# A change to a kernel

A Trainium2 kernel in raw Bass. Each change is traced through the code before it is run; then its result is given, and at the end why.

## The inputs

From the reference program:

~~~python
D_MODEL = 1024
BATCH = 1
SEQ = 256
DEPTH = 2
N_A_LAYERS = DEPTH // 2
N_B_LAYERS = DEPTH - N_A_LAYERS
N_SUBLAYERS = 3
GLA_HEADS = 4
GLA_DK = D_MODEL // 2 // GLA_HEADS
GLA_DV = D_MODEL // GLA_HEADS
GLA_GATE_RANK = 16
GLA_TAU = 16.0
GLA_CHUNK = 64
MLA_HEADS = 8
QK_NOPE = 128
QK_ROPE = 64
V_HEAD = 128
KV_LORA = 256
Q_LORA = 384
ROPE_THETA = 10000.0
Q_BLOCK = 128
D_FF = 2816
EPS = 1e-6
MAX_POS_OFFSET = 1024
N_MIXERS = 2
N_CONV_LAYERS = (DEPTH + N_MIXERS - 1) // N_MIXERS
N_ATTN_LAYERS = DEPTH // N_MIXERS
CONV_WIDTH = 3
ATT_HEADS = 8
ATT_HEAD_DIM = D_MODEL // (2 * ATT_HEADS)
PEER_HEADS = 8
PEER_KEYS = 128
PEER_N_EXPERTS = PEER_KEYS * PEER_KEYS
PEER_TOPK = 16
PEER_QK_DIM = 256
PEER_HALF = PEER_QK_DIM // 2
PEER_CHUNK = 128
DEEPNORM_ALPHA = (2.0 * DEPTH) ** 0.25
DEEPNORM_BETA = (8.0 * DEPTH) ** -0.25
LN_EPS = 1e-5
_drawn_inputs = setup_inputs
def setup_inputs(seed=0):
    out = dict(first_inputs(seed))
    for name, value in second_inputs(seed + 1).items():
        if name != "x":
            out[name + "_2"] = value
    return out
def setup_inputs(seed=0):
    import zlib
    import numpy as np
    out = dict(_drawn_inputs(seed))
    spreads = {}
    factors = {'kv_cond_b': 6.726, 'mla_g_q': 3.668, 'attn_subln_g_2': 22.784}
    for name, (base, spread) in spreads.items():
        noise = np.random.default_rng([zlib.crc32(name.encode()), seed]).standard_normal(out[name].shape)
        drawn = base * np.exp(spread * noise) if base else spread * noise
        out[name] = __import__('jax').numpy.asarray(drawn.astype(out[name].dtype))
    for name, factor in factors.items():
        out[name] = (out[name] * factor).astype(out[name].dtype)
    return out
~~~

## The kernel

This version passes the check below. Parts that the changes do not touch are left out, as marked.

~~~python
from contextlib import ExitStack
import numpy as np
import concourse.bass as bass
from concourse import mybir
F32 = mybir.dt.float32
I32 = mybir.dt.int32
U32 = mybir.dt.uint32
ALU = mybir.AluOpType
ACT = mybir.ActivationFunctionType
AX = mybir.AxisListType.X
P = 128
T = 256
TB = T // P
D = 1024
KD = D // P
HALF = 512
FF = 2816
FT = FF // P
# ... lines 19 to 22 left out
MH, NOPE, ROPE, VH, KVL, QL = 8, 128, 64, 128, 256, 384
THETA = 10000.0
AH, ADH = 8, 64
# ... lines 26 to 33 left out
MRING = 2
PAIRS = 8
# ... lines 36 to 42 stand in the diff
TURN_UNIT = (12, 15, 16, 17)
# ... lines 44 to 51 left out
class Turn:
    def __init__(self):
        self.n = 0
    def next(self, k=1):
        self.n += k
        return self.n
class Stage:
    def __init__(self, n, kind, which, unit, load, mod):
        self.n, self.kind, self.which = n, kind, which
        self.u, self.w, self.m = unit, load, mod
        self.mods = 2 * MOD_ROWS.get(kind, 3)
def plan(upto):
    stages, u, w, m = [], 0, 0, 0
    for n, (kind, which) in enumerate(STAGES[:upto]):
# ... lines 66 to 71 left out
    stages = plan(upto)
    with ExitStack() as ctx:
        _program(nc, ctx, a, out, stages)
def _program(nc, ctx, a, out, stages):
    def sb(name, shape, dt=F32):
        return ctx.enter_context(nc.sbuf_tensor(name, shape, dt))
    def sem(name):
        return ctx.enter_context(nc.semaphore(name))
    ring = sb("ring", [P, RING, 4096])
    mring = sb("mring", [P, MRING, 4, HALF])
    macc = sb("macc", [P, 2, HALF])
    brow = sb("brow", [P, 2, HALF])
    M = sb("M", [P, 2, 3, D])
    x = sb("x", [P, TB, D])
    h = sb("h", [P, TB, D])
    hT = sb("hT", [P, KD, T])
    arena = sb("arena", [P, ARENA])
    ident = sb("ident", [P, P])
    ones = sb("ones", [P, P])
    cvec = sb("cvec", [P, 2, KD])
    cact = sb("cact", [P, 2, KD])
# ... lines 93 to 114 left out
    actT = view(0, FT, T)
# ... lines 116 to 145 left out
    c_gb, c_gc, c_z = view(0, KD, T), view(2048, KD, T), view(4096, KD, T + 2)
    c_w = view(6288, 24)
    M_at = arena[:, 6400:9472].rearrange("p (v n) -> p v n", v=3)
    M_p1 = arena[:, 9472:12544].rearrange("p (v n) -> p v n", v=3)
# ... lines 150 to 161 left out
    p_diag = sb("p_diag", [P, PAIRS, P])
    gains = sb("gains", [P, KVL + QL + 2 * ADH])
# ... lines 164 to 170 left out
    s_e = gains[:, 320:384].rearrange("p (s n) -> p s n", s=2)
    s_sum = gains[:, 384:386]
# ... lines 173 to 180 stand in the diff
    psW = [ctx.enter_context(nc.psum_tensor(f"psW{i}", [P, HALF], F32)) for i in range(3)]
    psM = ctx.enter_context(nc.psum_tensor("psM", [P, HALF], F32))
# ... lines 183 to 185 left out
    m_loaded = [sem(f"m_loaded{i}") for i in range(MRING)]
    m_used = sem("m_used")
    b_loaded = [sem(f"b_loaded{i}") for i in range(2)]
    g_loaded = [sem(f"g_loaded{i}") for i in range(2)]
    ln_loaded = sem("ln_loaded")
    conv_ln_loaded = sem("conv_ln_loaded")
# ... lines 192 to 196 left out
    m_reduced = sem("m_reduced")
    m_stored = sem("m_stored")
    unit_full = sem("unit_full")
    unit_stored = sem("unit_stored")
    x_ready = sem("x_ready")
    h_ready = sem("h_ready")
# ... lines 203 to 205 left out
    cact_ready = sem("cact_ready")
# ... lines 207 to 213 left out
    pool_step = sem("pool_step")
# ... lines 215 to 225 stand in the diff
    d_stored = sem("d_stored")
# ... lines 227 to 238 left out
    diag_ready = sem("diag_ready")
# ... lines 240 to 245 stand in the diff
        return pair(s)[:, 0:D]
# ... lines 247 to 250 left out
    def slot(i, k, n):
        return ring[:, i % RING, 0:k * n].rearrange("p (k n) -> p k n", k=k)
# ... lines 253 to 302 left out
    landed, so_far = [], [0] * RING
# ... lines 304 to 307 left out
    def x_count(n):
        return TB * (1 + sum(s.kind != "kv" for s in stages[:n]))
    def h_count(n):
        return TB * sum(2 if s.kind == "gla" else 1 for s in stages[:n])
# ... lines 312 to 316 left out
    def output_done(eng, st, b):
        if b == 0:
            eng.wait_ge(first_ready, sum(s.kind != "kv" for s in stages[:st.n + 1]))
        else:
            eng.wait_ge(w_used, outputs[st.w + LOADS[st.kind] - 1])
    def mod_source(st):
# ... lines 323 to 325 left out
        if n < 7:
            layer, s = (0, n) if n < 3 else (1, n - 4)
            return (a["cond_w"][layer][:, 3 * D * s:3 * D * (s + 1)],
# ... lines 329 to 356 stand in the diff
    def first_row(n):
        return ring[:, n, 0:8 * HALF].rearrange("p (k n) -> p k n", k=8)
    def first_weights(eng, n):
        w = mod_source(stages[0])[0].rearrange("(p k) n -> p k n", p=P)
        eng.dma_start(first_row(n), w[:, :, HALF * n:HALF * (n + 1)]).then_inc(first_loaded[n], 16)
# ... lines 362 to 401 stand in the diff
        def fill(i):
            if i >= RING:
                slot_free(sp, i - RING)
            for d, s in loads[i][0]:
                sp.dma_start(d, s).then_inc(w_loaded[i % RING], 16)
        for i, name in enumerate(("c", "c_2")):
            sp.dma_start(cvec[:, i, :], a[name].rearrange("o (p k) -> p (o k)", p=P)).then_inc(c_loaded, 16)
        first_weights(sp, 1)
        first_weights(sp, 2)
        sp.dma_start(x[:], a["x"].rearrange("o (b p) n -> p (o b) n", p=P)).then_inc(x_loaded, 16)
# ... lines 412 to 425 left out
        sp.dma_start(cw24[:], a["conv_w_2"].rearrange("o w (k p) -> (o w k) p", p=P)).then_inc(misc_loaded, 16)
        def keys(which):
            sp.dma_start(t_sk, a["peer_sub_keys_2"][which].rearrange("s n d -> n s d")).then_inc(keys_loaded, 16)
        sp.wait_ge(first_used, 1)
        fill(1)
        for i in (2, 3):
            sp.wait_ge(first_summed, i - 1)
            fill(i)
        for st in stages:
            for j in range(RING if st.n == 0 else 0, LOADS[st.kind]):
                fill(st.w + j)
# ... lines 437 to 449 stand in the diff
                bb, cc = divmod(n - 2, CHUNKS)
                if CHUNK_UNIT[cc] is None:
                    sp.wait_ge(o_used, 4 * bb + cc - 11)
                else:
                    sp.wait_ge(a_full, FIRST_UNITS + BLOCK_UNITS * bb + CHUNK_UNIT[cc] + 1)
# ... lines 455 to 461 stand in the diff
                    sp.wait_ge(x_done, 2 * b + 1)
                    norm_rows(sp, 9, ln_loaded)
                if c == 18:
                    sp.wait_ge(x_done, 2 * b + 2)
                    norm_rows(sp, 8 if b == 0 else 10, ln_loaded)
                chunk(b, c)
                if b == 0 and c == 1:
                    sp.wait_ge(a_full, KEYS_UNIT + 1)
# ... lines 470 to 476 left out
        rows = a["peer_uv_2"].rearrange("l e n -> (l e) n")
# ... lines 478 to 490 left out
    def _(pool):
        chain = Turn()
        def link(ins):
            ins.then_inc(pool_step, 1)
# ... lines 495 to 501 stand in the diff
        pool.memset(ones[:], 1.0)
        pool.memset(eps6, EPS)
        pool.memset(eps5, LN_EPS)
        link(pool.affine_select(out=ident[:], in_=ident[:], compare_op=ALU.not_equal, fill=1.0, base=0,
                                pattern=[[-1, P]], channel_multiplier=1))
        link(pool.memset(tri[:], 1.0))
        link(pool.affine_select(out=tri[:], in_=tri[:], compare_op=ALU.is_ge, fill=0.0, base=0,
                                pattern=[[1, P]], channel_multiplier=-1))
# ... lines 510 to 512 left out
        link(pool.affine_select(out=dist[:], in_=dist[:], compare_op=ALU.is_ge, fill=-NEG, base=P,
# ... lines 514 to 555 stand in the diff
        t_h, t_att, t_turned = Turn(), Turn(), Turn()
# ... lines 557 to 561 left out
            pe.wait_ge(unit_stored, u + 1)
# ... lines 563 to 584 stand in the diff
                for i in range(MRING):
# ... lines 586 to 588 left out
                    ins.then_inc(m_used, 1)
# ... lines 590 to 594 left out
            else:
                pe.wait_ge(first_summed, n - 1)
                pe.matmul(psM[:], ones[:], macc[:, n % 2, :], start=True, stop=False)
# ... lines 598 to 606 stand in the diff
# ... lines 607 to 632 left out
        def by_weights(u, w, rhs, kd, tiles, c0=0):
            for t in range(0, tiles, 2):
                ps = open_unit(u)
                for j in range(2):
                    for k in range(kd):
                        ins = pe.matmul(ps[:, j * T:(j + 1) * T], w[:, k, c0 + (t + j) * P:c0 + (t + j + 1) * P],
                                        rhs[:, k, :], start=(k == 0), stop=(k == kd - 1))
                ins.then_inc(unit_full, 1)
                u += 1
            return u
        def by_tokens(u, w, lhs, kd, n):
# ... lines 644 to 650 stand in the diff
                for f in range(2):
# ... lines 652 to 659 stand in the diff
                for b in range(TB):
# ... lines 661 to 670 stand in the diff
                        arrived(i + k // 4)
                    ins = rows_of(k, b)
                    if b == 0 and k == kt - 1:
# ... lines 674 to 679 stand in the diff
            w = slot(st.w, KD, HALF)
            for b in range(TB):
# ... lines 682 to 688 stand in the diff
                w = slot(i, KD, HALF)
                for c in range(2):
                    ps = open_unit(u)
                    for part in range(2):
                        for k in range(KD):
                            ins = pe.matmul(ps[:, part * T:(part + 1) * T],
                                            w[:, k, part * 256 + c * P:part * 256 + (c + 1) * P], hT[:, k, :],
# ... lines 696 to 706 stand in the diff
# ... lines 707 to 718 left out
            for j in range(4):
# ... lines 720 to 724 left out
                if j == 0:
                    have(st.u + 5)
                    for b in range(TB):
                        ps = open_unit(u)
# ... lines 729 to 735 stand in the diff
# ... lines 736 to 742 left out
# ... lines 743 to 749 stand in the diff
# ... lines 750 to 773 left out
            for b in range(TB):
                for g in range(2):
# ... lines 776 to 788 left out
# ... lines 789 to 795 stand in the diff
            u = st.u
            arrived(i)
            for b in range(TB):
                u = turn_block(u, b)
# ... lines 800 to 806 stand in the diff
                    pe.transpose(ps[:, j * P:(j + 1) * P], kv_c[:, b, j * P:(j + 1) * P], ident[:])
# ... lines 808 to 819 stand in the diff
            arrived(i)
            for b in range(TB):
# ... lines 822 to 828 stand in the diff
# ... lines 829 to 832 left out
# ... lines 833 to 842 stand in the diff
# ... lines 843 to 877 left out
            for s, (b, g) in enumerate(steps):
# ... lines 879 to 881 left out
                turn(u, s, b)
# ... lines 883 to 889 stand in the diff
# ... lines 890 to 894 left out
            u = block_by_weights(u, slot(i, KD, HALF), 0)
# ... lines 896 to 908 stand in the diff
# ... lines 909 to 916 left out
        def turn_a(src, b):
            pe.wait_ge(h_ready, t_h.next())
# ... lines 919 to 1140 left out
        for st in stages[:-1]:
# ... lines 1142 to 1144 left out
    def _(act):
        t_step, t_in, t_var = Turn(), Turn(), Turn()
        def link(ins):
            ins.then_inc(act_step, 1)
            act.wait_ge(act_step, t_step.next())
# ... lines 1150 to 1209 left out
        def store_a(dst, src, scale=1.0):
# ... lines 1211 to 1388 left out
        def x_roots(st, b):
            if st.n < 7:
                act.wait_ge(x_ready, x_count(st.n) - TB + b + 1)
# ... lines 1392 to 1397 left out
        for st in stages[:-1]:
            table[st.kind](st)
# ... lines 1400 to 1407 stand in the diff
        tail()
    @block.vector
    def _(dve):
        t_step, t_act, t_root = Turn(), Turn(), Turn()
        def link(ins):
            ins.then_inc(dve_step, 1)
            dve.wait_ge(dve_step, t_step.next())
# ... lines 1415 to 1417 left out
        def store(u, dst, src):
            full(u)
            dve.tensor_copy(dst, src).then_inc(unit_stored, 1)
# ... lines 1421 to 1473 stand in the diff
                u = store(u, hT[:, 4 * g:4 * g + 4, b * P:(b + 1) * P], ps)
            return u
        def store_turned(u):
            for b in range(TB):
# ... lines 1478 to 1484 stand in the diff
                link(dve.reciprocal(roots[:, b:b + 1], roots[:, b:b + 1]))
                link(dve.scalar_tensor_tensor(h[:, b, :], x[:, b, :], roots[:, b:b + 1], M[:, par, 1, :],
                                              ALU.mult, ALU.mult))
            else:
                dve.wait_ge(x_ready, x_count(st.n) - TB + b + 1)
                link(dve.tensor_tensor(h[:, b, :], x[:, b, :], M[:, par, 1, :], ALU.mult))
# ... lines 1491 to 1497 stand in the diff
                link(dve.scalar_tensor_tensor(h[:, b, :], psF[:, b, :], roots[:, b:b + 1], M[:, par, 2, :],
                                              ALU.mult, ALU.mult))
                dve.tensor_tensor(x[:, b, :], x[:, b, :], h[:, b, :], ALU.add).then_inc(x_ready, 1)
# ... lines 1501 to 1503 left out
            normalise(b, 0).then_inc(x_ready, 1)
# ... lines 1505 to 1510 left out
        def normalise(b, loaded):
# ... lines 1512 to 1517 left out
            else:
                dve.wait_ge(conv_ln_loaded, 32)
            link(dve.tensor_tensor(x[:, b, :], x[:, b, :], ln[:, 0, :], ALU.mult))
            return dve.tensor_tensor(x[:, b, :], x[:, b, :], ln[:, 1, :], ALU.add)
        def ffn(st):
            u = st.u + 2
            sgb = sg.rearrange("p s (c t) -> p s c t", c=2)
            for b in range(TB):
                if b:
                    u = store_block(u, 1)
                ps = full(u)[:, T:2 * T].rearrange("p (c t) -> p c t", c=2)
# ... lines 1529 to 1553 stand in the diff
# ... lines 1554 to 1556 left out
            for j in range(4):
                dst = g_v if j < 2 else g_r
# ... lines 1559 to 1563 left out
                if j == 1:
                    for b in range(TB):
                        from_act()
                        link(dve.scalar_tensor_tensor(g_la[:, b, :], g_la[:, b, :], 0.0, g_tmp[:, b, :],
# ... lines 1568 to 1580 stand in the diff
# ... lines 1581 to 1609 left out
            for b in range(TB):
# ... lines 1611 to 1613 left out
                                                   ALU.mult, ALU.mult)
# ... lines 1615 to 1621 stand in the diff
            y1, y2 = dst[:, :, 0:ROPE // 2], dst[:, :, ROPE // 2:ROPE]
# ... lines 1623 to 1628 left out
        def kv(st):
# ... lines 1630 to 1636 left out
            for b in range(TB):
# ... lines 1638 to 1641 left out
# ... lines 1642 to 1662 stand in the diff
            for b in range(TB):
# ... lines 1664 to 1670 stand in the diff
                dve.scalar_tensor_tensor(m_c[:, b, :], m_c[:, b, :], stats[:, b:b + 1], g_ql,
                                         ALU.mult, ALU.mult).then_inc(yT_ready, 1)
            for b in range(TB):
# ... lines 1674 to 1680 stand in the diff
            for b in range(TB):
                raw = m_t[:, 2 * b:2 * b + 2, :].rearrange("p a (h c) -> p (a h) c", c=ROPE)
# ... lines 1683 to 1689 stand in the diff
                n = (s // 4 + 1) * P
# ... lines 1691 to 1693 left out
                dve.scalar_tensor_tensor(p, ps[:, :, 0:n], (NOPE + ROPE) ** -0.5,
                                         m_mask[:, 2 * P - n:].unsqueeze(1).to_broadcast([P, 2, n]),
                                         ALU.mult, ALU.add).then_inc(unit_stored, 1)
# ... lines 1697 to 1701 left out
            for s in range(8):
# ... lines 1703 to 1712 left out
                dst = m_pT[:, s % 2].rearrange("p (h k) t -> p h k t", h=2)[:, :, 0:b + 1, :]
# ... lines 1714 to 1720 stand in the diff
            u = store(u, c_w, psW[u % 3][:, 0:24])
            for b in range(TB):
# ... lines 1723 to 1729 stand in the diff
# ... lines 1730 to 1732 left out
                    else:
                        full(u)
# ... lines 1735 to 1741 stand in the diff
# ... lines 1742 to 1744 left out
                    else:
# ... lines 1746 to 1752 stand in the diff
# ... lines 1753 to 1896 left out
        def tail():
            beside = [first_choices(), attend(0), attend(1), finish_first()]
# ... lines 1899 to 1908 left out
        d_units = Turn()
# ... lines 1910 to 1916 stand in the diff
            dve.wait_ge(first_loaded[n], 16)
            w, acc = first_row(n), macc[:, n % 2, :]
            link(dve.tensor_scalar(acc, w[:, 0, :], cact[:, 0, 0:1], None, ALU.mult))
            for k in range(1, KD):
                ins = dve.scalar_tensor_tensor(acc, w[:, k, :], cact[:, 0, k:k + 1], acc, ALU.mult, ALU.add)
# ... lines 1922 to 1930 stand in the diff
        prepare(stages[0], 1)
# ... lines 1932 to 1958 left out
        for st in stages[:-1]:
# ... lines 1960 to 1994 left out
~~~

## The check

Each version is built for the chip and then run in the instruction-level simulator with its race detector on. The run must end, and the outputs must be finite and agree with the reference within bounds. A version can fail by a data race, a semaphore race, a deadlock, NaN or inf, wrong values, a read of memory that it has not written, or a refusal by the build. The simulator fills memory that was never written with NaN and refuses most reads of bytes that still belong to an earlier tile.

## Change 1, to the kernel above

~~~diff
--- before.py
+++ after.py
@@ -36,7 +36,7 @@
 GROUP = 2
 STEPS = NSLOT // GROUP
 CHUNKS = 24
-FAR = 12
+CONV_HALVES, CONV_ROWS = (2, 4, 4, 4, 0, 0), (0, 1, 2, 2, 2, 0)
 KEYS_UNIT, LAST_QUERY, SCORE_UNIT = 2, (7, 10, 14, 18), ((4, 11, 15, 19), (9, 13, 17, 20))
 FIRST_UNITS, BLOCK_UNITS = 21, 35
 CHUNK_UNIT = (2, 3, 4, 5, 6, 7, 8, 9, 10, 11, 13, 14, None, None, None, None, 23, 24, 25, 27, 28, 30, 31, 33)
@@ -173,8 +173,6 @@
     s_g = gout[:].rearrange("p (b n) -> p b n", b=TB)
     s_idx = lamt[:].bitcast(U32)
     s_oh = macc[:, 0, :].rearrange("p (n k) -> p n k", k=PK)
-    far_w = h[:].rearrange("p b (k n) -> p b k n", k=2)
-    far_acc = p_diag[:].rearrange("p s t -> p (s t)").rearrange("p (r n) -> p r n", r=2)
     invf = sb("invf", [P, ROPE // 2])
     cw24 = sb("cw24", [24, P])
     psF = ctx.enter_context(nc.psum_tensor("psF", [P, TB, D], F32))
@@ -215,11 +213,6 @@
     state_ready = sem("state_ready")
     idx_ready = sem("idx_ready")
     first_used = sem("first_used")
-    far_loaded = [sem(f"far_loaded{i}") for i in range(2)]
-    far_bias_loaded = sem("far_bias_loaded")
-    far_used = sem("far_used")
-    far_reduced = sem("far_reduced")
-    far_stored = sem("far_stored")
     a_full = sem("a_full")
     a_stored = sem("a_stored")
     d_full = sem("d_full")
@@ -240,6 +233,7 @@
     stored = sem("stored")
     last = stages[-1]
     ffn3, conv7, peer8 = stages[6:9]
+    attn9, peer10 = Stage(9, "attn", 0, 0, 0, 0), Stage(10, "peer", 1, 0, 0, 0)
     def pair(s):
         return ring[:, (s // 2 + peer8.w) % RING, (s % 2) * 2 * D:(s % 2 + 1) * 2 * D]
     def row_u(s):
@@ -329,28 +323,26 @@
                     a["cond_b"][layer][3 * D * s:3 * D * (s + 1)], 0)
         i, m = divmod(n - 7, 2)
         return a["ada_w_2"][i, m], a["ada_b_2"][i, m], 1
-    pieces = [(st, j) for st in stages for j in range(st.mods)]
-    def early(st):
-        return 4 if st.kind in ("ffn", "peer") else st.mods
-    def hooked(st, q, of):
-        turn = list(range(st.m + early(st), st.m + st.mods))
-        if st.n + 1 < len(stages):
-            nx = stages[st.n + 1]
-            if st is conv7:
-                turn = list(range(nx.m + 4, nx.m + 6))
-            else:
-                turn += range(nx.m, nx.m + early(nx))
-            if st is ffn3:
-                turn += range(peer8.m, peer8.m + 4)
-        return turn[len(turn) * max(q - 1, 0) // of:len(turn) * q // of]
-    def half(n):
-        return 2 * (n - 3)
+    def rows_of(n, lo, hi):
+        st = (stages + [attn9, peer10])[n]
+        return [(st, j) for j in range(lo, hi)]
+    beside = {0: rows_of(0, 4, 6) + rows_of(1, 0, 6) + rows_of(2, 0, 4),
+              2: rows_of(2, 4, 6) + rows_of(3, 0, 4) + rows_of(4, 0, 4),
+              4: rows_of(4, 4, 6) + rows_of(5, 0, 6) + rows_of(6, 0, 4),
+              6: rows_of(6, 4, 6) + rows_of(7, 0, 6) + rows_of(8, 0, 4) + rows_of(9, 0, 6),
+              7: rows_of(8, 4, 6) + rows_of(10, 0, 6)}
+    pieces = [row for n in (0, 2, 4, 6, 7) for row in beside[n]]
+    def first_piece(st):
+        return sum(len(rows) for n, rows in beside.items() if n < st.n)
+    def halves_done(st, unit):
+        rate = 3 if st is ffn3 else 2
+        return min(2 * len(beside[st.n]), max(unit - 1, 0) * rate // 2)
+    def row_at(st, unit):
+        return sum(2 * r + 2 <= halves_done(st, unit - 2) for r in range(len(beside[st.n])))
     def have_weights(eng, i):
         eng.wait_ge(m_loaded[i % MRING], 16 * (i // MRING + 1))
-    def have_bias(eng, n):
-        eng.wait_ge(b_loaded[n % 2], 16 * ((n - 4) // 2 + 1))
     def modulation_weights(eng, i):
-        st, j = pieces[i // 2 + 3 if i >= 2 else 0]
+        st, j = pieces[i // 2 - 1] if i >= 2 else (stages[0], 0)
         w = mod_source(st)[0].rearrange("(p k) n -> p k n", p=P)
         q = i % 2
         eng.dma_start(mring[:, i % MRING], w[:, 4 * q:4 * q + 4, HALF * j:HALF * (j + 1)]).then_inc(m_loaded[i % MRING], 16)
@@ -362,40 +354,30 @@
     def bias_row(eng, n):
         st, j = pieces[n]
         b = mod_source(st)[1].rearrange("(o n) -> o n", o=1)
+        if n >= 2:
+            eng.wait_ge(m_used, 2 * n)
         eng.dma_start(brow[0:1, n % 2, :], b[:, HALF * j:HALF * (j + 1)])\
             .then_inc(b_loaded[n % 2], 16)
-    def far_source(r):
-        m, j = divmod(r, 6)
-        return a["ada_w_2"][1, m].rearrange("(p k) n -> p k n", p=P)[:, :, HALF * j:HALF * (j + 1)]
-    def far_row(r):
-        m, j = divmod(r, 6)
-        return (M_p1 if m else M_at)[:, j // 2, (j % 2) * HALF:(j % 2 + 1) * HALF]
-    def far_quarters(eng, r):
-        for q in range(4):
-            n = 4 * r + q
-            if n >= 2:
-                eng.wait_ge(far_used, n - 1)
-            eng.dma_start(far_w[:, n % 2], far_source(r)[:, 2 * q:2 * q + 2, :]).then_inc(far_loaded[n % 2], 16)
+    def row_target(st, j):
+        m = (M_at, M_p1)[st.n - 9] if st.n >= 9 else M[:, st.n % 2]
+        return m[:, j // 2, (j % 2) * HALF:(j % 2 + 1) * HALF]
     def norm_rows(eng, n, landed):
         i, m = divmod(n - 7, 2)
         for j, name in enumerate(("ln_g_2", "ln_b_2")):
             eng.dma_start(ln[:, j, :], a[name][i, m:m + 1, :].to_broadcast([P, D])).then_inc(landed, 16)
-    def gains(eng, st):
+    def gain(eng, st, kind):
         par = st.n % 2
         if st.n >= 2:
-            eng.wait_ge(x_ready, x_count(st.n - 1))
-            if stages[st.n - 2].kind == "kv":
-                eng.wait_ge(h_ready, h_count(st.n - 1))
-        if st.n >= 7:
-            norm_rows(eng, st.n, conv_ln_loaded)
-        elif st.kind == "kv":
-            eng.dma_start(M[:, par, 1, :], a["kv_g_in"].rearrange("(o n) -> o n", o=1).to_broadcast([P, D]))\
-                .then_inc(g_loaded[par], 32)
+            if kind == 1:
+                eng.wait_ge(h_ready, h_count(st.n - 2) + TB)
+            else:
+                eng.wait_ge(x_ready, x_count(st.n - 1))
+        if st.kind == "kv":
+            g = a["kv_g_in"].rearrange("(o n) -> o n", o=1)
         else:
             layer, s = (0, st.n) if st.n < 3 else (1, st.n - 4)
-            for j in range(2):
-                eng.dma_start(M[:, par, 1 + j, :], a["norm_g"][layer, s, j:j + 1, :].to_broadcast([P, D]))\
-                    .then_inc(g_loaded[par], 16)
+            g = a["norm_g"][layer, s, kind - 1:kind, :]
+        eng.dma_start(M[:, par, kind, :], g.to_broadcast([P, D])).then_inc(g_loaded[par], 32 if st.kind == "kv" else 16)
     block = ctx.enter_context(nc.Block())
     @block.sync
     def _(sp):
@@ -437,13 +419,6 @@
                 if st is peer8 and j == 1:
                     sp.wait_ge(yT_ready, 7)
                     keys(0)
-                if st is ffn3 and j == 3:
-                    sp.wait_ge(x_ready, x_count(6))
-                    for m, dst in ((0, M_at), (1, M_p1)):
-                        b = a["ada_b_2"][1, m].rearrange("(o n) -> o n", o=1)
-                        sp.dma_start(dst.rearrange("p v n -> p (v n)"), b.to_broadcast([P, 3 * D])).then_inc(far_bias_loaded, 16)
-                if st is ffn3 and j >= 4 and j - 4 < FAR:
-                    far_quarters(sp, j - 4)
         def chunk(b, c):
             n = CHUNKS * b + c
             if n >= 2:
@@ -455,7 +430,7 @@
             sp.dma_start(mring[:, n % 2].rearrange("p k n -> p (k n)"), a["tail_w_2"][c]).then_inc(chunk_loaded[n % 2], 16)
         sp.wait_ge(x_ready, x_count(8))
         norm_rows(sp, 8, ln_loaded)
-        sp.wait_ge(m_used, half(len(pieces)))
+        sp.wait_ge(m_used, 2 * len(pieces) + 2)
         for b in range(TB):
             for c in range(CHUNKS):
                 if c == 6:
@@ -495,7 +470,8 @@
             pool.wait_ge(pool_step, chain.next())
         for i in range(MRING):
             modulation_weights(pool, i)
-        gains(pool, stages[0])
+        gain(pool, stages[0], 1)
+        gain(pool, stages[0], 2)
         pool.dma_start(arena[0:1, 12544:14592], mod_source(stages[0])[1].rearrange("(o n) -> o n", o=1)[:, 0:4 * HALF])\
             .then_inc(first_bias_loaded, 16)
         link(pool.memset(ident[:], 0.0))
@@ -514,42 +490,16 @@
                                 pattern=[[-1, 2 * P]], channel_multiplier=1))
         link(pool.iota(p_iota.bitcast(I32), [[1, PK]], base=0, channel_multiplier=0))
         pool.tensor_copy(p_iota, p_iota.bitcast(I32)).then_inc(const_ready, 1)
-        def load(i):
-            pool.wait_ge(m_used, i - MRING + 1)
-            modulation_weights(pool, i)
-        def modulation(st):
-            for j in range(0 if st.n else 4, st.mods):
-                n = st.m + j
-                if n >= 6:
-                    pool.wait_ge(m_reduced, n - 1)
-                bias_row(pool, n)
-                acc = macc[:, n % 2, :]
-                for q in range(2):
-                    i = half(n) + q
-                    have_weights(pool, i)
-                    w, c = mring[:, i % MRING], cact[:, int(st.n >= 7), 4 * q:4 * q + 4]
-                    link(pool.tensor_tensor(w, w, c.unsqueeze(2).to_broadcast([P, 4, HALF]), ALU.mult))
-                    link(pool.tensor_tensor(w[:, 0:2], w[:, 0:2], w[:, 2:4], ALU.add))
-                    if q:
-                        link(pool.tensor_tensor(acc, acc, w[:, 0, :], ALU.add))
-                        link(pool.tensor_tensor(acc, acc, w[:, 1, :], ALU.add))
-                        have_bias(pool, n)
-                        ins = pool.tensor_tensor(acc[0:1], acc[0:1], brow[0:1, n % 2, :], ALU.add)
-                    else:
-                        if n < 6:
-                            pool.wait_ge(m_reduced, n - 1)
-                        ins = pool.tensor_tensor(acc, w[:, 0, :], w[:, 1, :], ALU.add)
-                    ins.then_inc(m_used, 1)
-                    pool.wait_ge(m_used, i + 1)
-                    if i + MRING < half(len(pieces)):
-                        load(i + MRING)
-                if j == 1 and st.n and st is not peer8:
-                    gains(pool, st)
-        pool.wait_ge(cact_ready, 1)
-        for i in range(MRING, 2 * MRING):
-            load(i)
-        for st in stages:
-            modulation(st)
+        for n, (st, j) in enumerate(pieces):
+            if st.n < 7 and st.n and j in (2, 4):
+                gain(pool, st, j // 2)
+            if st is conv7 and j == 0:
+                pool.wait_ge(x_ready, x_count(6))
+                norm_rows(pool, 7, conv_ln_loaded)
+            bias_row(pool, n)
+            for i in (2 * n + 2, 2 * n + 3):
+                pool.wait_ge(m_used, i - MRING + 1)
+                modulation_weights(pool, i)
         pool_gathers(pool)
     @block.tensor
     def _(pe):
@@ -563,22 +513,18 @@
         def arrived(i):
             pe.wait_ge(w_loaded[i % RING], landed[i])
         rows_taken = Turn()
-        far_taken = Turn()
         def row_bank():
             if rows_taken.n:
                 pe.wait_ge(m_stored, rows_taken.n)
-            if far_taken.n:
-                pe.wait_ge(far_stored, far_taken.n)
-        def sum_row(n):
+        def sum_row():
+            n = rows_taken.n - 4
             row_bank()
-            pe.wait_ge(m_used, half(n) + 2)
+            pe.wait_ge(m_used, 2 * n + 4)
             pe.matmul(psM[:], ones[:], macc[:, n % 2, :], start=True, stop=True).then_inc(m_reduced, 1)
             rows_taken.next()
-        def far_sum(r):
-            row_bank()
-            pe.wait_ge(far_used, 4 * r + 4)
-            pe.matmul(psM[:], ones[:], far_acc[:, r % 2, :], start=True, stop=True).then_inc(far_reduced, 1)
-            far_taken.next()
+        def sums_at(st, unit):
+            for _ in range(row_at(st, unit) - row_at(st, unit - 1)):
+                sum_row()
         def first_modulation(n):
             row_bank()
             if n == 0:
@@ -598,9 +544,6 @@
             pe.wait_ge(first_bias_loaded, 16)
             pe.matmul(psM[:], ones[0:1, :], first_bias[:, n, :], start=False, stop=True).then_inc(m_reduced, 1)
             rows_taken.next()
-        def hook(st, q, of):
-            for n in hooked(st, q, of):
-                sum_row(n)
         def turn_block(u, b):
             pe.wait_ge(h_ready, t_h.next())
             for g in range(2):
@@ -644,7 +587,7 @@
             for b in range(TB):
                 u = block_by_tokens(u, w, lhs, kd, n, b)
             return u
-        def project(st, i, lhs, kt, of):
+        def project(st, i, lhs, kt):
             tail = 4 * ((kt - 1) // 4 - 1)
             def rows_of(k, b):
                 w = slot(i + k // 4, 4, D)
@@ -652,8 +595,6 @@
                     ins = pe.matmul(psF[:, b, f * HALF:(f + 1) * HALF], lhs[:, k, b * P:(b + 1) * P],
                                     w[:, k % 4, f * HALF:(f + 1) * HALF], start=(k == 0), stop=(k == kt - 1))
                 return ins
-            if tail == 0:
-                hook(st, of, of)
             for k in range(tail):
                 if k % 4 == 0:
                     arrived(i + k // 4)
@@ -661,10 +602,14 @@
                     ins = rows_of(k, b)
                 if k % 4 == 3:
                     ins.then_inc(w_used, 1)
-                if k == 3:
-                    hook(st, of, of)
-                if st is ffn3 and k in (3, 7, 11):
-                    far_sum(9 + k // 4)
+                if k % 4 == 3:
+                    late = rows_taken.n - 4 - first_piece(st)
+                    if k == 3:
+                        late = row_at(st, FT + 1) - late
+                    else:
+                        late = min(1, len(beside[st.n]) - late)
+                    for _ in range(late):
+                        sum_row()
             for b in range(TB):
                 for k in range(tail, kt):
                     if b == 0 and k % 4 == 0:
@@ -674,6 +619,9 @@
                         ins.then_inc(first_ready, 1)
                     if b == 1 and (k % 4 == 3 or k == kt - 1):
                         ins.then_inc(w_used, 1)
+                if b == 0 and st is conv7:
+                    while rows_taken.n - 4 < len(pieces):
+                        sum_row()
         def ffn(st):
             u = st.u
             arrived(st.w)
@@ -682,7 +630,6 @@
                 u = turn_block(u, b)
                 have(u - 1)
                 u = block_by_weights(u, w, b)
-            hook(st, 0, 11)
             for s in range(1, 11):
                 i = st.w + s
                 arrived(i)
@@ -696,11 +643,9 @@
                                             start=(k == 0), stop=(k == KD - 1))
                     ins.then_inc(unit_full, 1)
                     u += 1
-                hook(st, s, 11)
-                if st is ffn3 and s >= 2:
-                    far_sum(s - 2)
+                    sums_at(st, 2 * s + c)
             have(u - 1)
-            project(st, st.w + 11, actT, FT, 11)
+            project(st, st.w + 11, actT, FT)
         def gla(st):
             i = st.w
             u = turn_block(st.u, 0)
@@ -729,7 +674,6 @@
                         pe.matmul(ps[:], g_low[0:GRANK, b * P:(b + 1) * P], g_wup[0:GRANK, :], start=True, stop=False)
                         pe.matmul(ps[:], ones[0:1, :], brs, start=False, stop=True).then_inc(unit_full, 1)
                         u += 1
-                hook(st, j, 6)
             pe.wait_ge(state_ready, 1)
             for g in range(2):
                 ps = open_unit(u)
@@ -743,7 +687,6 @@
             for j in range(2):
                 arrived(i + 5 + j)
                 u = by_weights(u, slot(i + 5 + j, KD, HALF), hT, KD, 4)
-                hook(st, 4 + j, 6)
             pe.wait_ge(state_ready, 2)
             for b in range(TB):
                 ps = open_unit(u)
@@ -789,7 +732,7 @@
                     u += 1
             u = transposes(u)
             have(u - 1)
-            project(st, i + 7, hT, KD, 6)
+            project(st, i + 7, hT, KD)
             assert u == st.u + UNITS["gla"]
         def kv(st):
             i = st.w
@@ -800,7 +743,6 @@
                 have(u - 1)
                 u = block_by_tokens(u, slot(i, KD, KVL + ROPE), hT, KD, KVL + ROPE, b)
             for b in range(TB):
-                hook(st, b, TB + 1)
                 pe.wait_ge(yT_ready, t_turned.next())
                 ps = open_unit(u)
                 for j in range(2):
@@ -808,12 +750,10 @@
                 pe.transpose(ps[:, 2 * P:3 * P], kv_r[:, b, :], ident[:]).then_inc(unit_full, 1)
                 u += 1
             have(u - 1)
-            hook(st, TB, TB + 1)
             for j in range(2):
                 arrived(i + 1 + j)
                 u = by_weights(u, slot_kv(i + 1 + j, 0), kv_cT, 2, 4)
                 u = by_tokens(u, slot_kv(i + 1 + j, 1), kv_cT, 2, HALF)
-            hook(st, TB + 1, TB + 1)
         def mla(st):
             i = st.w
             u = st.u
@@ -822,7 +762,6 @@
                 u = turn_block(u, b)
                 have(u - 1)
                 u = block_by_tokens(u, slot(i, KD, QL), hT, KD, QL, b)
-            hook(st, 0, 3)
             for b in range(TB):
                 pe.wait_ge(yT_ready, t_turned.next())
                 ps = open_unit(u)
@@ -833,10 +772,8 @@
             have(u - 1)
             arrived(i + 1)
             u = by_weights(u, slot(i + 1, 3, D), m_cT, 3, 8)
-            hook(st, 1, 3)
             arrived(i + 2)
             u = by_tokens(u, slot(i + 2, 3, 512), m_cT, 3, 512)
-            hook(st, 2, 3)
             for b in range(TB):
                 pe.wait_ge(yT_ready, t_turned.next())
                 ps = open_unit(u)
@@ -883,7 +820,7 @@
                 value(u + 1, s, b, g)
                 u += 2
             have(u - 1)
-            project(st, i + 3, hT, KD, 3)
+            project(st, i + 3, hT, KD)
         def conv(st):
             i = st.w
             u = turn_block(st.u, 0)
@@ -896,13 +833,14 @@
             u = turn_block(u, 1)
             have(u - 1)
             u = block_by_weights(u, slot(i, KD, HALF), 1)
-            hook(st, 0, 6)
             for j in range(1, 6):
                 arrived(i + j)
-                u = by_weights(u, slot(i + j, KD, HALF), hT, KD, 4)
-                hook(st, j, 6)
+                for c in range(2):
+                    u = by_weights(u, slot(i + j, KD, HALF), hT, KD, 2, 2 * c * P)
+                    if CONV_ROWS[j] > c:
+                        sum_row()
             pe.wait_ge(yT_ready, t_turned.next())
-            project(st, i + 6, c_gc, KD, 6)
+            project(st, i + 6, c_gc, KD)
         a_units, d_units = Turn(), Turn()
         def open_a():
             if a_units.n >= 2:
@@ -1400,8 +1338,6 @@
             for b in range(TB):
                 if st.kind not in ("kv", "conv"):
                     output_done(act, st, b)
-                    if st is ffn3:
-                        act.wait_ge(far_used, 4 * FAR)
                     root_mean_square(st, psF[:, b, :], b)
                 if st.n < 6:
                     x_roots(stages[st.n + 1], b)
@@ -1421,53 +1357,47 @@
             return u + 1
         def from_act(k=1):
             dve.wait_ge(act_result_ready, t_act.next(k))
-        def store_row(st, j):
-            dve.wait_ge(m_reduced, st.m + j + 1)
-            kind, half = divmod(j, 2)
-            dst = M[:, st.n % 2, kind, half * HALF:(half + 1) * HALF]
+        rows_taken, halves_taken = Turn(), Turn()
+        def half_step():
+            i = halves_taken.n + 2
+            n, q = divmod(halves_taken.n, 2)
+            st = pieces[n][0]
+            if q == 0:
+                dve.wait_ge(m_reduced, n + 3)
+            have_weights(dve, i)
+            acc = macc[:, n % 2, :]
+            for k in range(4):
+                w, c = mring[:, i % MRING, k, :], cact[:, int(st.n >= 7), 4 * q + k:4 * q + k + 1]
+                if q == k == 0:
+                    ins = dve.tensor_scalar(acc, w, c, None, ALU.mult)
+                else:
+                    ins = dve.scalar_tensor_tensor(acc, w, c, acc, ALU.mult, ALU.add)
+                if k < 3 or q:
+                    link(ins)
+            if q:
+                dve.wait_ge(b_loaded[n % 2], 16 * (n // 2 + 1))
+                ins = dve.tensor_tensor(acc[0:1], acc[0:1], brow[0:1, n % 2, :], ALU.add)
+            ins.then_inc(m_used, 1)
+            dve.wait_ge(m_used, i + 1)
+            halves_taken.next()
+        def store_row():
+            n = rows_taken.n
+            st, j = pieces[n - 4] if n >= 4 else (stages[0], n)
+            dve.wait_ge(m_reduced, n + 1)
+            kind, dst = j // 2, row_target(st, j)
             if kind == 0:
                 ins = dve.tensor_copy(dst, psM[:])
             elif st.n >= 7:
                 ins = dve.tensor_scalar(dst, psM[:], 1.0, None, ALU.add)
             else:
-                dve.wait_ge(g_loaded[st.n % 2], 32 * (st.n // 2 + 1))
+                dve.wait_ge(g_loaded[st.n % 2], 32 * (st.n // 2) + (32 if st.kind == "kv" else 16 * kind))
                 if kind == 1:
                     ins = dve.scalar_tensor_tensor(dst, psM[:], 1.0, dst, ALU.add, ALU.mult)
                 else:
                     ins = dve.scalar_tensor_tensor(dst, psM[:], 0.5 if st.kind == "ffn" else 1.0, dst,
                                                    ALU.mult, ALU.mult)
             ins.then_inc(m_stored, 1)
-        def hook(st, q, of):
-            for n in hooked(st, q, of):
-                store_row(*pieces[n])
-        def far_half(n):
-            r = n // 2
-            if n % 2 == 0 and r >= 2:
-                dve.wait_ge(far_reduced, r - 1)
-            for q in (2 * (n % 2), 2 * (n % 2) + 1):
-                k = 4 * r + q
-                dve.wait_ge(far_loaded[k % 2], 16 * (k // 2 + 1))
-                for j in range(2):
-                    w, acc = far_w[:, k % 2, j, :], far_acc[:, r % 2, :]
-                    c = cact[:, 1, 2 * q + j:2 * q + j + 1]
-                    if q == j == 0:
-                        link(dve.tensor_scalar(acc, w, c, None, ALU.mult))
-                    else:
-                        ins = dve.scalar_tensor_tensor(acc, w, c, acc, ALU.mult, ALU.add)
-                        if j == 0:
-                            link(ins)
-                ins.then_inc(far_used, 1)
-                dve.wait_ge(far_used, k + 1)
-        def far_store(r):
-            dve.wait_ge(far_reduced, r + 1)
-            if r == 0:
-                dve.wait_ge(far_bias_loaded, 32)
-            dst = far_row(r)
-            if r % 6 < 2:
-                ins = dve.tensor_tensor(dst, dst, psM[:], ALU.add)
-            else:
-                ins = dve.scalar_tensor_tensor(dst, psM[:], 1.0, dst, ALU.add, ALU.add)
-            ins.then_inc(far_stored, 1)
+            rows_taken.next()
         def store_block(u, b):
             for g in range(2):
                 ps = psW[u % 3][:].rearrange("p (j t) -> p j t", j=4)
@@ -1478,7 +1408,7 @@
                 u = store_block(u, b)
             return u
         def prepare(st, b):
-            dve.wait_ge(m_stored, st.m + early(st))
+            dve.wait_ge(m_stored, 4 if st.n == 0 else 5 + pieces.index((st, 3)))
             par = st.n % 2
             if st.n < 7:
                 dve.wait_ge(root_ready, t_root.next())
@@ -1491,7 +1421,7 @@
             dve.tensor_tensor(h[:, b, :], h[:, b, :], M[:, par, 0, :], ALU.add).then_inc(h_ready, 1)
         def finish(st, b):
             par = st.n % 2
-            dve.wait_ge(m_stored, st.m + st.mods)
+            dve.wait_ge(m_stored, 5 + pieces.index((st, 5)))
             if st.n < 7:
                 dve.wait_ge(root_ready, t_root.next())
                 link(dve.reciprocal(roots[:, b:b + 1], roots[:, b:b + 1]))
@@ -1529,25 +1459,21 @@
                 dve.wait_ge(gate_ready, t_gate.next())
                 dve.tensor_tensor(actT[:, 0:2, b * P:(b + 1) * P], sgb[:, b], ps, ALU.mult).then_inc(unit_stored, 1)
                 u += 1
-            hook(st, 0, 11)
             for j in range(2, FT):
                 ps = full(u)
                 dve.wait_ge(gate_ready, t_gate.next())
                 dve.tensor_tensor(actT[:, j, :], sg[:, j % 2, :], ps[:, T:2 * T], ALU.mult).then_inc(unit_stored, 1)
                 u += 1
-                if st is ffn3:
-                    far_half(j - 2)
-                if j % 2:
-                    hook(st, j // 2, 11)
-                    if st is ffn3 and j >= 5:
-                        far_store((j - 5) // 2)
-            hook(st, 11, 11)
-            if st is ffn3:
-                far_store(9)
-                for r in (10, 11):
-                    far_half(2 * r)
-                    far_half(2 * r + 1)
-                    far_store(r)
+                for _ in range(halves_done(st, j) - halves_done(st, j - 1)):
+                    half_step()
+                for _ in range(row_at(st, j) - row_at(st, j - 1)):
+                    store_row()
+            while rows_taken.n - 4 - first_piece(st) < row_at(st, FT + 1):
+                store_row()
+            while rows_taken.n - 4 - first_piece(st) < len(beside[st.n]):
+                half_step()
+                half_step()
+                store_row()
         def gla(st):
             dve.memset(g_att, 0.0)
             u = st.u + 2
@@ -1568,13 +1494,11 @@
                                                       ALU.min, ALU.subtract))
                         ins = dve.tensor_scalar(g_la[:, b, :], g_la[:, b, :], 1.0 / GTAU, None, ALU.mult)
                     ins.then_inc(state_ready, 1)
-                hook(st, j, 6)
             for g in range(2):
                 u = store(u, g_b[:, 2 * g:2 * g + 2, :], psW[u % 3][:].rearrange("p (a b) -> p a b", a=2))
             for j, dst in enumerate((g_q, g_k)):
                 for g in range(2):
                     u = store(u, dst[:, 2 * g:2 * g + 2, :], psW[u % 3][:].rearrange("p (a b) -> p a b", a=2))
-                hook(st, 4 + j, 6)
             from_act(4)
             dve.wait_ge(unit_stored, u)
             dec = stats[:, 16:32].rearrange("p (a b) -> p a b", a=GH)
@@ -1615,7 +1539,6 @@
                 link(ins)
                 dve.tensor_tensor(h[:, b, :], h[:, b, :], g_r[:, b, :], ALU.mult).then_inc(h_ready, 1)
             u = store_turned(u)
-            hook(st, 6, 6)
         def rotate(dst, src, b, heads, tmp):
             cs = [rope[:, i, b, :].unsqueeze(1).to_broadcast([P, heads, ROPE // 2]) for i in range(2)]
             x1, x2 = src[:, :, 0:ROPE // 2], src[:, :, ROPE // 2:ROPE]
@@ -1642,21 +1565,18 @@
                 tmp = view(2048, 2, 1, ROPE // 2)
                 link(rotate(kv_r[:, b:b + 1, 0:ROPE], kv_raw[:, b:b + 1, KVL:], b, 1, tmp))
                 dve.tensor_copy(kv_r[:, b, ROPE:], kv_r[:, b, 0:ROPE]).then_inc(yT_ready, 1)
-                hook(st, b, TB + 1)
             for b in range(TB):
                 ps = full(u)
                 dve.tensor_copy(kv_cT[:, :, b * P:(b + 1) * P], ps[:, 0:2 * P].rearrange("p (a b) -> p a b", a=2))
                 dve.tensor_copy(krT[0:ROPE, 0, b * P:(b + 1) * P], ps[0:ROPE, 2 * P:3 * P])
                 dve.tensor_copy(krT[ROPE:, 1, b * P:(b + 1) * P], ps[ROPE:, 2 * P:3 * P]).then_inc(unit_stored, 1)
                 u += 1
-            hook(st, TB, TB + 1)
             for j in range(2):
                 for g in range(2):
                     u = store(u, knT[:, 4 * j + 2 * g:4 * j + 2 * g + 2, :],
                               psW[u % 3][:].rearrange("p (a b) -> p a b", a=2))
                 for b in range(TB):
                     u = store(u, vmla[:, b, j * HALF:(j + 1) * HALF], psW[u % 3][:])
-            hook(st, TB + 1, TB + 1)
         def mla(st):
             dve.tensor_scalar(m_mask, dist[:], 1e30, NEG, ALU.is_ge, ALU.mult)
             u = st.u + 2
@@ -1664,7 +1584,6 @@
                 if b:
                     u = store_block(u, 1)
                 u = store(u, m_c[:, b, :], psW[u % 3][:, 0:QL])
-            hook(st, 0, 3)
             for b in range(TB):
                 from_act()
                 link(dve.reciprocal(stats[:, b:b + 1], stats[:, b:b + 1]))
@@ -1674,7 +1593,6 @@
                 u = store(u, m_cT[:, :, b * P:(b + 1) * P], psW[u % 3][:, 0:QL].rearrange("p (a b) -> p a b", a=3))
             for g in range(4):
                 u = store(u, m_qnT[:, 2 * g:2 * g + 2, :], psW[u % 3][:].rearrange("p (a b) -> p a b", a=2))
-            hook(st, 1, 3)
             for b in range(TB):
                 u = store(u, m_t[:, 2 * b:2 * b + 2, :], psW[u % 3][:].rearrange("p (a b) -> p a b", a=2))
             dve.wait_ge(unit_stored, u)
@@ -1683,7 +1601,6 @@
                 dst = m_qr[:, b, :].rearrange("p (h c) -> p h c", c=ROPE)
                 tmp = h[:, b, 0:512].rearrange("p (a h c) -> p a h c", a=2, h=MH)
                 rotate(dst, raw, b, MH, tmp).then_inc(yT_ready, 1)
-            hook(st, 2, 3)
             for b in range(TB):
                 u = store(u, m_qrT[:, :, b * P:(b + 1) * P], psW[u % 3][:].rearrange("p (a b) -> p a b", a=4))
             def masked(u, s):
@@ -1714,7 +1631,6 @@
                 u = store(u, dst, src)
                 u = store(u, hT[:, 2 * g:2 * g + 2, b * P:(b + 1) * P],
                           psW[u % 3][:, 0:2 * P].rearrange("p (a b) -> p a b", a=2))
-            hook(st, 3, 3)
         def conv(st):
             dve.memset(c_z[:, :, 0:2], 0.0)
             u = st.u + 2
@@ -1723,7 +1639,8 @@
                 if b:
                     u = store_block(u, 1)
                 u = store(u, c_gb[:, 0:4, b * P:(b + 1) * P], psW[u % 3][:].rearrange("p (a b) -> p a b", a=4))
-            hook(st, 0, 6)
+            for _ in range(CONV_HALVES[0]):
+                half_step()
             for j in range(1, 6):
                 for g in range(2):
                     ps = psW[u % 3][:].rearrange("p (a b) -> p a b", a=2)
@@ -1735,7 +1652,10 @@
                         dve.tensor_tensor(c_z[:, k:k + 2, 2:], c_gc[:, k:k + 2, :], ps, ALU.mult)\
                             .then_inc(unit_stored, 1)
                         u += 1
-                hook(st, j, 6)
+                    for _ in range(CONV_HALVES[j] // 2):
+                        half_step()
+                    if CONV_ROWS[j] > g:
+                        store_row()
             dve.wait_ge(unit_stored, u)
             for w in range(3):
                 for k in range(KD):
@@ -1746,7 +1666,10 @@
                         ins = dve.scalar_tensor_tensor(c_gc[:, k, :], z, c, c_gc[:, k, :], ALU.mult, ALU.add)
                 link(ins)
             dve.tensor_tensor(c_gc, c_gc, c_gb, ALU.mult).then_inc(yT_ready, 1)
-            hook(st, 6, 6)
+            while rows_taken.n - 4 < len(pieces):
+                half_step()
+                half_step()
+                store_row()
         def pause(clock, step):
             while clock.n < step:
                 clock.next()
@@ -1910,7 +1833,7 @@
         t_gate = Turn()
         dve.wait_ge(cact_ready, 1)
         dve.tensor_copy(cb, cact[:, 0, :].unsqueeze(2).to_broadcast([P, KD, P])).then_inc(cb_ready, 1)
-        store_row(stages[0], 0)
+        store_row()
         dve.wait_ge(x_loaded, 16)
         dve.sem_inc(x_ready, TB)
         for n in (2, 3):
@@ -1922,9 +1845,9 @@
                 if k < KD - 1:
                     link(ins)
             ins.then_inc(first_summed, 1)
-            store_row(stages[0], n - 1)
+            store_row()
         dve.wait_ge(const_ready, 1)
-        store_row(stages[0], 3)
+        store_row()
         table = {"ffn": ffn, "gla": gla, "kv": kv, "mla": mla, "conv": conv}
         prepare(stages[0], 0)
         store_block(stages[0].u, 0)
~~~

### Trace

1. Hunks, in order.
- Constants: `FAR` goes; `CONV_HALVES, CONV_ROWS` come.
- Views and semaphores: `far_w`, `far_acc` and the `far_*` semaphores go.
- Stages: `attn9` and `peer10` are added.
- Schedule: `beside`, `pieces`, `halves_done` and `row_at` replace `hooked`. `modulation_weights`, `bias_row` and `row_target` change.
- `gains` (both gains, one call) becomes `gain(eng, st, kind)`, which touches `M` and `g_loaded`.
- SP: the far loads go, and the wait becomes `2 * len(pieces) + 2`.
- Pool: two `gain` calls at the start. The arithmetic leaves Pool, and a DMA-only loop remains.
- PE: `sum_row()` takes no index; `sums_at`, `project` and conv get new sum points (psM, macc).
- ACT: the `far_used` wait goes.
- DVE: `half_step` does the multiply-adds on mring, macc and brow. `store_row` waits on `m_reduced` and `g_loaded`. `prepare` and `finish` get new counts. Hooks go in gla, kv and mla; in ffn and conv `half_step` and `store_row` calls replace them.

2. Row counts. `beside` has 12, 10, 12, 18 and 8 rows, so 60 pieces. Rows 0 to 3 of stage 0 are stored first, so piece p is the `m_stored` count p+5. `prepare` waits `5 + pieces.index((st, 3))`, and `finish` the same with 5; both agree. For stage 0 `finish`, (st,5) is index 1, count 6.

3. Is mring reused too soon? Piece n loads halves 2n+2 and 2n+3, after `pool.wait_ge(m_used, i - MRING + 1)`. For i=2 that is 1, met by the PE increments at the start; for i=121 it is 120. Half i raises `m_used` to i+1, so slot i-2 has been consumed. SP's final 122 equals 2·60+2. The ring is ordered.

4. Is macc overwritten before its sum? `half_step` at q=0 waits `m_reduced >= n+3`. For n=0 that is 3: stage 0's row 2, which used macc[0], is reduced. For n=1 it is 4, covering row 3. For n=59 it is 62, covering piece 57. PE waits `2 * n + 4` before reading. brow for piece n waits `m_used >= 2n`, which is piece n-2 finished. Each half links its accumulator chain, except the last instruction, whose `m_used` is waited on. This is closed.

5. Can PE and DVE wait on each other in ffn? At unit j both count `row_at(st, j)`, which uses the halves of unit j-2. Stage 0: `halves_done(21)` = 20, so 10 rows by unit 23 and 2 remaining. `project` takes them at k=7 and k=11, with tail = 16. Stage 6 at rate 3: 30 halves, 15 rows, and 3 more at k=7, 11 and 15. Stage 2: 20 halves and 10 rows, none left. DVE's two closing loops give the same numbers. `row_bank` waits the previous `m_stored`, which DVE has already queued. No cycle appears.

6. Conv: halves 2+4+4+4 = 14 make 7 rows, and `CONV_ROWS` sums to 7. Row 8 is formed after `yT_ready` on DVE and summed by PE between b=0 and b=1. `by_weights(..., 2, 2 * c * P)` covers columns 0 to 255 and 256 to 511. The counts match.

7. Early rows of stage n+2 go into M of the same parity while stage n runs. They are kinds 0 and 1 only, read in stage n's `prepare`, already past on DVE; `finish` reads kind 2. `gain` kind 1 waits `h_count(st.n - 2) + TB`, and kind 2 waits `x_count(st.n - 1)`. For stage 5 kind 2 that is `x_count(4)` = 8, stage 2 finished, and kv's printed read is of index 1. The buffer is free when it is overwritten.

8. M_at and M_p1 occupy arena columns 6400 to 12543; actT ends at 5632, and c_w at 6312. The rows are written during and after stage 6, by DVE, behind its own `finish` of stage 5. The layout of sg and the tail's reads are left out.

9. Does each `g_loaded` wait name a complete transfer? The old `gains` issued both DMAs on `g_loaded[par]`, and DVE waited `32 * (st.n // 2 + 1)`, the total. The new wait is `32 * (st.n // 2) + (32 if st.kind == "kv" else 16 * kind)`. For stage 0, kind 1, it is 16.

10. What is in flight then? Pool issues `gain(pool, stages[0], 1)` and `gain(pool, stages[0], 2)` back to back, and stage 0 has no wait inside `gain`. Both raise `g_loaded[0]` by 16. DVE's row 2 (`kind` = 1) waits for 16 and then reads and writes M[:,0,1]. The Trainium skill on DMA states that engines finish independently, each posting +1, and that two DMAs sharing a semaphore let such a wait pass before the earlier one has landed. Nine increments of the first and seven of the second make 16.

11. Does another line close it? Could Pool's issue order do so? The same page says placing DMAs on one queue does not order their completion. DVE's other waits before row 2 (`m_reduced` 3, `first_loaded`, `x_loaded`) concern other transfers; `const_ready` comes only after row 2. Nothing waits for the first gain alone, so the question stays open on every schedule.

12. Does it recur? Stage 1: kind 1 is issued at piece 4 and kind 2 at piece 6. Between them Pool waits at most `m_used >= 12`, which is piece 4's accumulation, not its `store_row`. So `g_loaded[1] >= 16` has two candidates too. Kv's single DMA of 32 has a proper total.

13. Removed waits: ACT's `far_used` guarded h used as far_w, and that use is gone. `tensor_scalar` and `scalar_tensor_tensor` with one PSUM input and an SBUF dst are legal.

14. Weighing: steps 9 to 11 give a wait for 16 with two unordered DMAs feeding the semaphore, at the first gain row, before anything else doubtful. The matching unordered access to M[:,0,1] is a consequence of that wait. No deadlock or count fault was found. The forecast is a semaphore race on `g_loaded[0]`; a pass remains possible only if the simulator treats one queue's completions as ordered.

Verdict before the run: it fails with a semaphore race (chance of passing: 17 in 100).

### Result

The version passed the check. It also gave the right result on a Trainium2 chip.

## Why change 1 passed

A near version failed with a semaphore race:

~~~text
SemaphoreRace: DVE (I-12713) waits for semaphore $112 g_loaded1 >= 48, which can be met part-way through Pool (I-568) (incremented it to 64): on hardware the wait may pass before all of it has landed.
~~~

From that version to this one:

~~~diff
--- before.py
+++ after.py
@@ -1391,7 +1391,5 @@
                 ins = dve.tensor_scalar(dst, psM[:], 1.0, None, ALU.add)
             else:
-                dve.wait_ge(g_loaded[st.n % 2], 32 * (st.n // 2) + 16 * kind)
-                if st.kind == "kv":
-                    dve.wait_ge(g_loaded[st.n % 2], 32 * (st.n // 2) + 32)
+                dve.wait_ge(g_loaded[st.n % 2], 32 * (st.n // 2) + (32 if st.kind == "kv" else 16 * kind))
                 if kind == 1:
                     ins = dve.scalar_tensor_tensor(dst, psM[:], 1.0, dst, ALU.add, ALU.mult)
~~~

The weak place is the kv stage. Its one gain DMA carries `then_inc(g_loaded[par], 32 ...)` and takes `g_loaded[1]` from 32 to 64. In `store_row` the wait is `32 * (st.n // 2) + (32 if st.kind == "kv" else 16 * kind)`, so for `st.n` = 3 it is 64, the end of that DMA. Other stages end their two DMAs at 16 and 32 above the base (parity 1: 16, 32, 64, 80, 96), and every wait names one of these totals.

The near version first waited `32 * (st.n // 2) + 16 * kind`, which is 48 for kv. That is the message's `g_loaded1 >= 48`, met part-way through the Pool increment to 64. The second wait, for 64, stood before the use of `dst`, but the first was still refused. Rule, from the message: a wait must not be satisfiable part-way through one DMA's increment.

Two 16-increment DMAs on one semaphore, waited for at 16, were not refused. The Trainium skill on DMA warns of that pattern. It also says every SWDGE engine posts a +1 that lands after that engine's earlier writes. Each waited gain is followed on Pool by a DMA already awaited (`first_bias_loaded`, or the row's own weights), so it has likely landed; this is inference.

The trace in hindsight. Step 11 went wrong with "so the question stays open on every schedule". It treated `m_reduced` 3 as concerning other transfers. `first_modulation` has `pe.wait_ge(first_bias_loaded, 16)` before its `m_reduced` increment, and Pool issues that bias DMA after both gains. By the Trainium skill on DMA, its sixteen SWDGE increments follow each engine's earlier writes. Step 10's nine-and-seven mix can therefore occur, but likely not at the time DVE reads row 2.

Step 12 held the answer: `m_used >= 12` means piece 4's weights have landed, and Pool issued those after `gain(pool, st, 1)`. So kind 1 has likely landed before kind 2 is issued. The recurrence it claims does not hold. Step 14 carries the slip of step 11 into its forecast of a semaphore race on `g_loaded[0]`, which the run did not show.

Step 12 was right that kv's single DMA of 32 "has a proper total", the point the near version broke. Step 7's remark that kv reads index 1 omits index 0, harmlessly: `prepare` reads both.

To carry over. When one wait is split per DMA on a shared semaphore, compare each threshold with the running totals, stage by stage, including stages whose single DMA adds 32. Before calling two in-flight SWDGE DMAs ambiguous, look for a later Pool DMA the reader has already awaited in full.
